# A change to a kernel

A Trainium2 kernel in raw Bass. Each change is traced through the code before it is run; then its result is given, and at the end why.

## The inputs

From the reference program:

~~~python
D_MODEL = 1024
BATCH = 1
SEQ = 256
DEPTH = 2
N_A_LAYERS = (DEPTH + 1) // 2
N_B_LAYERS = DEPTH // 2
DIFF_HEAD_DIM = 64
DIFF_V_DIM = 2 * DIFF_HEAD_DIM
DIFF_HEADS = D_MODEL // DIFF_V_DIM
MOBA_HEAD_DIM = 64
MOBA_HEADS = D_MODEL // MOBA_HEAD_DIM
MOBA_BLOCK = 256
MOBA_TOPK = 3
D_FF = 4 * D_MODEL
REL_BUCKETS = 32
REL_MAX_DIST = 128
REL_HEADS = 2 * DIFF_HEADS
Q_BLOCK = 128
DEEPNORM_ALPHA = (2 * DEPTH) ** 0.25
DEEPNORM_BETA = (8 * DEPTH) ** -0.25
LN_EPS = 1e-5
N_MIXERS = 2
N_HEADS = 16
HEAD_DIM = 64
ATTN_WIDTH = N_HEADS * HEAD_DIM
NSA_KV_GROUPS = 4
NSA_Q_PER_GROUP = N_HEADS // NSA_KV_GROUPS
CMP_BLOCK = 32
CMP_STRIDE = 16
CMP_HIDDEN = 2 * HEAD_DIM
SLC_BLOCK = 64
SLC_TOPK = 16
WINDOW = 512
FORCE_SCORE = 1.0e4
NSA_IN_COLS = ATTN_WIDTH + 6 * NSA_KV_GROUPS * HEAD_DIM + 3 * N_HEADS
FOX_IN_COLS = 3 * ATTN_WIDTH + N_HEADS
FOX_F_BIAS_INIT = 3.0
ROPE_THETA = 10000.0
PEER_HEADS = 8
PEER_N_KEYS = 128
PEER_N_EXPERTS = PEER_N_KEYS * PEER_N_KEYS
def setup_inputs(seed=0):
    out = dict(first_inputs(seed))
    for name, value in second_inputs(seed + 1).items():
        if name != "x":
            out[name + "_2"] = value
    return out
def setup_inputs(seed=0):
    import zlib
    import numpy as np
    out = dict(_drawn_inputs(seed))
    spreads = {}
    factors = {'lam_a': 8.0,
     'subln_a': 8.0,
     'l0_attn_norm_2': 6.565,
     'l0_cmp_pe_k_2': 8.0,
     'l0_cmp_pe_v_2': 8.0,
     'l0_ffn_norm_2': 8.0,
     'l0_peer_wq_2': 3.946,
     'l0_peer_keys_2': 3.954,
     'l0_peer_u_2': 4.386,
     'l0_peer_v_2': 3.958,
     'l1_attn_norm_2': 6.081,
     'l1_f_bias_2': 4.15,
     'l1_ffn_norm_2': 8.0,
     'l1_peer_wq_2': 4.276,
     'l1_peer_keys_2': 4.287,
     'l1_peer_u_2': 4.701,
     'l1_peer_v_2': 4.228,
     'final_norm_2': 2.791}
    for name, (base, spread) in spreads.items():
        noise = np.random.default_rng([zlib.crc32(name.encode()), seed]).standard_normal(out[name].shape)
        drawn = base * np.exp(spread * noise) if base else spread * noise
        out[name] = __import__('jax').numpy.asarray(drawn.astype(out[name].dtype))
    for name, factor in factors.items():
        out[name] = (out[name] * factor).astype(out[name].dtype)
    return out
~~~

## The kernel

This version passes the check below. Parts that the changes do not touch are left out, as marked.

~~~python
from contextlib import ExitStack
import math
import numpy as np
import concourse.bass as bass
from concourse import mybir
F32 = mybir.dt.float32
F32R = mybir.dt.float32r
U32 = mybir.dt.uint32
ALU = mybir.AluOpType
ACT = mybir.ActivationFunctionType
AX = mybir.AxisListType
P = 128
SEQ = 256
TILES = SEQ // P
D = 1024
KT = D // P
D_FF = 4 * D
NC = 512
PANEL = KT * NC
HD = 64
# ... lines 21 to 30 left out
GROUPS, PER_GROUP = 4, 4
CMP_BLOCK, CMP_STRIDE = 32, 16
N_CMP = (SEQ - CMP_BLOCK) // CMP_STRIDE + 1
CW = 16
CMP_KT = CMP_BLOCK * HD // P
# ... lines 36 to 39 left out
MLP_CH = D_FF // NC
PCOLS = 3 * D
LINE = 384
SEQUENCE = (["in0"] * 6 + ["out0"] * 2 + ["mlp0"] * 16 + ["in1"] * 6 + ["out1"] * 2 + ["mlp1"] * 16
            + ["nsa"] * 5)
N_PANELS = len(SEQUENCE)
FIRST = {name: SEQUENCE.index(name) for name in SEQUENCE}
CMP, NSA_OUT, WQ0, FOX, WQ1 = (N_PANELS + n for n in (0, 4, 6, 10, 18))
# ... lines 48 to 51 left out
BATCHES = HEADS // BATCH
FRONT_BANKS, SHADOW_BANKS = range(2, 8), range(2, 6)
def in_batch(kind, t, b):
    return [f"{kind}{b}{x}" for x in ("ab" if kind == "S" else ("a", "ab")[t])]
SOURCES = ("selected", "window")
NSA_BATCHES = len(SOURCES) * GROUPS
MIDDLE = [["A0", "A1", "T0", "T1"],
          ["T2", "T3", "D0", "E0"],
          ["H0", "S0a", "S0b", "!E0"],
          ["H1", "S1a", "S1b", "P0a", "!E1", "B0", "B1"],
          ["H2", "G0", "G1", "S2a", "S2b", "P1a", "O0", "!E2", "C0"],
          ["H3", "S3a", "S3b", "P2a", "O1", "!E3"],
          ["G2", "c0", "S4a", "S4b", "P3a", "O2", "!m", "!E4", "!x", "G3"],
# ... lines 65 to 73 stand in the diff
        names = in_batch("S", t, i) if i < NSA_BATCHES else []
        names = names + ([f"O{i - 2}"] if i >= 2 else [])
        names = names + (in_batch("P", t, i - 1) if 1 <= i <= NSA_BATCHES else [])
        plan.append((6 + i, names))
    return plan + [(16, ["o0", "o1"]), (17, ["u0"]), (18, ["u1"])]
def fox_plan(t):
    plan = [(2, ["x0", "x1"]), (3, ["f", "q0"]), (4, ["q1", "Q0"]), (5, ["c", "k0", "Q1"]),
            (6, ["k1", "K0"]), (7, ["v0", "K1"]), (8, ["v1"])]
    for i in range(BATCHES + 2):
        names = in_batch("S", t, i) if i < BATCHES else []
        names = names + ([f"O{i - 2}"] if i >= 2 else [])
        names = names + (in_batch("P", t, i - 1) if 1 <= i <= BATCHES else [])
        plan.append((9 + i, names))
    return plan + [(15, ["o0", "o1"]), (16, ["u0"]), (17, ["u1"])]
# ... lines 88 to 91 left out
STAGES = [("middle", -20, list(enumerate(MIDDLE))),
# ... lines 93 to 96 left out
ORDER = [(stage, name) for stage, _, plan in STAGES for _, names in plan for name in names if name[0] != "!"]
NUMBER = {key: n for n, key in enumerate(ORDER)}
N_MIDDLE = sum(key[0] == "middle" for key in ORDER)
BANK = [FRONT_BANKS[n % len(FRONT_BANKS)] if n < N_MIDDLE else SHADOW_BANKS[n % len(SHADOW_BANKS)]
        for n in range(len(ORDER))]
# ... lines 102 to 108 stand in the diff
USES = [key for key in ORDER if key[1][0] in "wqkvuH" and key not in IN_ROWS]
SOFTENED = [(stage, int(name[1])) for stage, name in ORDER if name[0] == "O"]
NORM_NUMBER = {("nsa", 0): 1, ("nsa", 1): 2, ("fox", 0): 3, ("ffn1", 0): 4, ("fox", 1): 5, ("ffn1", 1): 6}
def panel_source(key):
    stage, name = key
    if name[0] == "H":
        return CMP + int(name[1])
    if stage in ("middle", "nsa1"):
        return NSA_OUT + int(name[1])
    base = {"route0": WQ0, "route1": WQ1}.get(stage[:-1], FOX)
    return base + WEIGHTS[name[0]] + int(name[1])
LATE_RANKS = [24, 25, 26, 27, 35, 36, 37, 38]
CHOSEN = [[(0, 1), (1, 3), (3, P_HEADS)]] + [[(0, P_HEADS // 2), (P_HEADS // 2, P_HEADS)]] * 3
CHOICES = {"route00": [-1, 1, 7], "route01": [28, 40], "route10": [28, 40], "route11": [28, 40]}
def ranked_at(stage, begin, head):
# ... lines 124 to 130 left out
def piece_of(window, slot):
    return pieces_before(window) + sum(first * TOPK <= slot for first, _ in CHOSEN[window])
# ... lines 133 to 148 left out
CONSTS = {"ident": P, "causal": S_COLS, "upto": TILES * SEQ, "rcos": TILES * HD, "rsin": TILES * HD,
          "cbias": TILES * CW, "cmask": TILES * CW, "bdmask": 8, "iota": TOPK}
# ... lines 151 to 165 left out
def shape_constants():
    c = np.zeros((P, C_COLS), np.float32)
    def put(name, a):
        at, w = C_AT[name]
# ... lines 170 to 177 left out
    half = HD // 2
# ... lines 179 to 225 left out
def over(base, dims):
    return bass.AP(base.tensor, base.offset, [list(base.ap[0])] + [list(d) for d in dims])
def build(nc, x, panels, gains, consts, line_consts, rel_bias, lam, subln, small, fbias, keys, u0, v0, u1, v1, out,
# ... lines 229 to 231 left out
    with ExitStack() as ctx:
        def sb(name, shape, dt=F32):
            return ctx.enter_context(nc.sbuf_tensor(name, shape, dt))
        def sem(name):
            return ctx.enter_context(nc.semaphore(name))
# ... lines 237 to 265 left out
        with ExitStack() as as_float32:
            ring, scratch, pj, Z = [as_float32.enter_context(nc.sbuf_tensor(name, shape, F32)) for name, shape in (
# ... lines 268 to 276 left out
        def const(name, parts=P):
            at, w = C_AT[name]
            return cst[0:parts, at:at + w]
# ... lines 280 to 282 left out
        ident = const("ident")
# ... lines 284 to 286 left out
        class Cut:
            def __init__(self, at=0, region=None):
                self.at, self.region = at, Z if region is None else region
            def __call__(self, *dims, dt=None, parts=P):
                n = int(np.prod(dims))
                a = self.region[0:parts, self.at:self.at + n]
# ... lines 293 to 304 left out
        stage = [z(TILES, 2, P) for _ in range(2)]
        qkT = [z(SEQ + CW + SEQ) for _ in range(2)]
        turned_qk = [over(a, [[SEQ + CW, 2], [1, SEQ]]) for a in qkT]
        S = [z(2, S_COLS) for _ in range(2)]
        PT = [z(2, S_COLS) for _ in range(2)]
        otmp = [z(4 * P) for _ in range(2)]
        z = Cut(0)
        cmp_s = z(TILES, HEADS, CW)
        kcT = z(GROUPS, 2, CW)
        bd = z(2, 8, HD)
        cmp_pt = z(TILES, 2, P)
        blk = [z(CMP_KT, 2, CW) for _ in range(4)]
        hid_act = [z(2 * P, parts=2 * CW) for _ in range(2)]
        hidT = z(2 * GROUPS, CW)
        hv = z(GROUPS, P)
        assert z.at <= HI_AT
        z = Cut(0)
        rot = [z(2 * GROUPS * HD) for _ in range(2)]
        z = Cut(att_at)
        assert att_at == HI_AT
        z.at += 2 * PANEL + KT * SEQ
        hb = z(TILES, NC)
# ... lines 327 to 341 left out
        urow = [z(D) for _ in range(RING)]
        vrow = [z(D) for _ in range(RING)]
        diag = [z(P) for _ in range(RING)]
        squares = Z[:, Z_WORDS - TILES * P:]
        in_rows = [Z[:, at * D:at * D + PANEL] for at in (RING // 2, RING, RING + RING // 2)]
        z = Cut(0, ring.rearrange("p s d -> p (s d)"))
        vrow += [z(D) for _ in range(WIDE - RING)]
        z = Cut(0, o[:, 1, :])
        diag += [z(P) for _ in range(WIDE - RING)]
# ... lines 351 to 355 left out
        z.at = keys_at
# ... lines 357 to 365 left out
        tokT = o[:, 1, :].rearrange("p (a b) -> p a b", a=KT)
# ... lines 367 to 382 left out
        landed = [[sem(f"panel{s}_half{half}_landed") for half in range(2)] for s in range(2)]
        panel_used = sem("panel_used")
        in_rows_landed = [sem(f"panel_in_rows{n}_landed") for n in range(len(IN_ROWS))]
# ... lines 386 to 429 left out
        bank_filled = sem("bank_filled")
        act_emptied = sem("act_emptied")
        dve_emptied = sem("dve_emptied")
# ... lines 433 to 470 left out
        def merged(stages):
            due = [(next(steps), n, steps) for n, steps in enumerate(stages)]
            while due:
                tick, n, steps = min(due, key=lambda d: d[:2])
# ... lines 475 to 477 left out
        def shadow_bank(key):
            return ps[:, BANK[NUMBER[key]], :]
        def block_of(key):
            return 0 if key[0] in ("middle", "fox0") else 1, int(key[1][1]), 2
        def softened(key):
            return SOFTENED.index((key[0], int(key[1][1]))) + 1
        def soft_of(key):
            t, i, depth = block_of(key)
# ... lines 486 to 488 left out
        def soft_turned(key):
            t, i, depth = block_of(key)
# ... lines 491 to 493 left out
        def filled(eng, key):
            eng.wait_ge(bank_filled, NUMBER[key] + 1)
        def emptied(eng, key):
            eng.wait_ge(dve_emptied if by_dve(key) else act_emptied, EMPTIED[key])
        block = ctx.enter_context(nc.Block())
        @block.sync
        def _(sp):
            sp.dma_start(h[:, :, :], x.rearrange("(t p) d -> p t d", p=P)).then_inc(first_loaded, 16)
            def load(n, half, slot):
                at = slice(half * PANEL // 2, (half + 1) * PANEL // 2)
                sp.dma_start(ring[:, slot, at], panels[n, :, at]).then_inc(landed[slot][half], 16)
            for s in range(2):
                if s == 1:
                    sp.wait_ge(landed[0][1], 16)
                for half in range(2):
                    load(s, half, s)
            pairs = N_PANELS // 2
            with sp.Fori(1, pairs) as i:
                for s in range(2):
                    for half in range(2):
                        sp.wait_ge(panel_used, i * 4 + (2 * s - 3 + half))
                        load(i * 2 + s, half, s)
            for n in range(2 * pairs, N_PANELS):
                for half in range(2):
                    sp.wait_ge(panel_used, 2 * n - 3 + half)
                    load(n, half, n % 2)
            def load_in_rows(n):
                sp.dma_start(in_rows[n], panels[panel_source(IN_ROWS[n])]).then_inc(in_rows_landed[n], 16)
            for i, key in enumerate(USES):
                n = N_PANELS + i
                if i < 2:
                    sp.wait_ge(panel_used, 2 * (n - 1))
                else:
                    filled(sp, USES[i - 2])
                sp.dma_start(ring[:, n % 2, :], panels[panel_source(key)]).then_inc(landed[n % 2][0], 16)
                if key == ("middle", "H3"):
                    load_in_rows(1)
                    load_in_rows(2)
                elif key == ("middle", "u1"):
                    filled(sp, ("middle", "C1"))
                    load_in_rows(0)
            for t in range(TILES):
                sp.wait_ge(final_ready, t + 1)
                sp.dma_start(out[t * P:(t + 1) * P, :], xn[:, t, :]).then_inc(out_landed, 16)
            sp.wait_ge(out_landed, 16 * TILES)
        @block.tensor
        def _(pe):
            phase = Phases(pe)
            mm, tr = nc.tensor.matmul, nc.tensor.transpose
            def transposed(turn, t):
                src = {"h": h, "xn": xn, "o": o}[TURNED[turn]]
                for kt in range(KT):
# ... lines 546 to 548 left out
                    last = tr(ps[:, 4 + 2 * t + kt // 4, at:at + P], src[:, t, kt * P:(kt + 1) * P], ident)
# ... lines 550 to 554 left out
            def idle(n, to=7):
                for _ in range(n):
                    mm(ps[:, to, :], zero[:, :], const("upto"), start=True, stop=True)
# ... lines 558 to 561 left out
            def three(out, lhs, rhs, start, stop):
                (a, b), (c, d) = lhs, rhs
                mm(out, b, c, start=start, stop=False)
                mm(out, a, d, start=False, stop=False)
                return mm(out, a, c, start=False, stop=stop)
            def tokens(k, t):
                return [a[:, k, t * P:(t + 1) * P] for a in (xT, xT_lo)]
            def project(first, split, count, done, begin=None):
                def one(i2, u, leads=False, begin=None):
                    slot = (first + u) % 2
                    parts = ring_hi[:, slot, :], ring_lo[:, slot, :]
                    pe.wait_ge(proj_read, i2 * 2 + (2 * (done + u) + 2))
                    for t in range(TILES):
                        if leads and t > 0:
                            second_tile()
                        for k in range(KT):
                            if leads:
                                turned(t, k)
                            if t == 0 and k % (KT // CHUNKS) == 0:
                                pe.wait_ge(lo_ready, i2 * CHUNKS + (CHUNKS * (split + u) + k * CHUNKS // KT + 1))
# ... lines 582 to 604 left out
            def project_out(first, done):
                for t in range(TILES):
                    for u in range(2):
                        slot = (first + u) % 2
                        parts = ring_hi[:, slot, :], ring_lo[:, slot, :]
# ... lines 610 to 613 left out
                        for k in range(KT):
                            if u == 0:
                                turned(t, k)
                            if t == 0 and k % (KT // CHUNKS) == 0:
                                pe.wait_ge(lo_ready, CHUNKS * (first + u) + k * CHUNKS // KT + 1)
# ... lines 619 to 761 left out
                        last = block(2 * MLP_CH - 1, hT[1], k, 1, n, stop=k == 3)
                    last.then_inc(down_done, 1)
                pe.drain().then_inc(panel_used, 2)
            def bank(key):
                last = held_before(NUMBER[key], BANK[NUMBER[key]])
                if last is not None:
                    emptied(pe, ORDER[last])
                return shadow_bank(key)
            def late_panel(key):
                if key in IN_ROWS:
                    pe.wait_ge(in_rows_landed[IN_ROWS.index(key)], 16)
                    return in_rows[IN_ROWS.index(key)]
                n = N_PANELS + USES.index(key)
                pe.wait_ge(landed[n % 2][0], 16 * (n // 2 + 1))
                return ring[:, n % 2, :]
            def expert_slice(tick):
                for n in range(tick * SLICE, (tick + 1) * SLICE):
                    slot, s = n % SLOTS, v_place(n)
                    if n in SUMMED:
                        continue
                    if slot == 0 and n > 0:
# ... lines 783 to 785 left out
                    for c in range(2):
                        last = mm(ps[:, c, :], diag[s], vrow[s][:, c * NC:(c + 1) * NC],
                                  start=slot == 0, stop=slot == SLOTS - 1 or n == SUMMED[-1] - 1)
                    last.then_inc(v_used, 1)
            def turn_half(key, src):
                to, b = bank(key), int(key[1][1])
                for k in range(4):
                    last = tr(to[:, k * P:(k + 1) * P], src[:, (4 * b + k) * P:(4 * b + k + 1) * P], ident)
                last.then_inc(bank_filled, 1)
            def turn_projected(key, blocks):
                emptied(pe, (key[0], key[1].lower()))
                to = bank(key)
# ... lines 798 to 807 stand in the diff
                    yield begin + tick
                    for name in names:
                        key = stage, name
                        if name[0] == "y":
                            if key == ("route00", "y0"):
# ... lines 813 to 815 left out
                        elif name[0] == "i":
                            emptied(pe, (stage, "y1"))
                            w, b, to = late_panel((stage, "i0")), int(name[1]), bank(key)
                            for k in range(KT):
                                at = k * NC + b * NC // 2
                                last = mm(to[:, 0:NC // 2], tokT[:, k, :], w[:, at:at + NC // 2], start=k == 0, stop=k == KT - 1)
                            last.then_inc(bank_filled, 1)
                        elif name[0] == "j":
                            b = int(name[1])
                            emptied(pe, (stage, f"i{b}"))
                            to = bank(key)
                            for j in range(2):
                                last = tr(to[:, j * P:(j + 1) * P], wqT[:, 2 * b + j, :], ident)
                            last.then_inc(bank_filled, 1)
                        elif name[0] == "w":
                            emptied(pe, (stage, "y1"))
                            project_late(key)
# ... lines 833 to 835 left out
                        else:
                            i, blocks, turned = int(name[1]), *((2, "j") if name[0] == "t" else (4, "W"))
                            emptied(pe, (stage, f"{turned}{i}"))
                            pe.wait_ge(keys_landed, 16 * (layer + 1))
                            to = bank(key)
                            for j in range(blocks):
                                last = mm(to[:, j * P:(j + 1) * P], wqT[:, blocks * i + j, :], keysT[:, blocks * i + j, :],
                                          start=True, stop=True)
                            last.then_inc(bank_filled, 1)
            def turn_shares(key):
                t, i, depth = block_of(key)
                pe.wait_ge(soft_ready, softened(key))
                to, at = bank(key), BATCH * P * "ab".index(key[1][2])
                for j in range(BATCH):
                    last = tr(to[:, j * P:(j + 1) * P], soft_of(key)[:, at + j * P:at + (j + 1) * P], ident)
                last.then_inc(bank_filled, 1)
            def weigh(key, values):
                t, i, depth = block_of(key)
                emptied(pe, (key[0], in_batch("P", t, i)[-1]))
                to = bank(key)
                for j in range(BATCH):
                    for kb in range(t + 1):
                        last = mm(to[:, j * HD:(j + 1) * HD], soft_turned(key)[:, j * (t + 1) + kb, :], values[j][kb],
                                  start=kb == 0, stop=kb == t)
# ... lines 860 to 866 stand in the diff
                    m, keys_of, to = "ab".index(key[1][2]), (t + 1) * P, bank(key)
                    own = slice(m * HD, (m + 1) * HD)
                    for j in range(BATCH // 2):
                        last = mm(to[:, j * keys_of:(j + 1) * keys_of], turned_q[t][own, g * BATCH // 2 + j, :],
                                  turned_k[own, source, g, 0:keys_of], start=True, stop=True)
                    last.then_inc(bank_filled, 1)
                elif kind == "P":
                    turn_shares(key)
                else:
                    at = KV_AT + (3 + 2 * source) * GROUPS * HD + g * HD
                    kept = PCOLS - (2 - source) * GROUPS * HD + g * HD
                    if t == 1:
# ... lines 879 to 891 stand in the diff
                    last = tr(to[:, j * P:(j + 1) * P], a, ident)
                last.then_inc(bank_filled, 1)
            def middle(stage, begin, plan):
                pe.wait_ge(proj_read, 2 * AHEAD + 2 * done)
                for tick, names in plan:
                    yield begin + tick
                    for name in names:
                        key, kind, i = (stage, name), name[0], int(name[1]) if name[1].isdigit() else 0
                        idle(BETWEEN.get(name, 0), 0)
                        if NUMBER.get(key) == 2:
                            pe.wait_ge(gate_exps_ready, 1)
                        if kind in "AB":
                            t = "AB".index(kind)
                            pe.wait_ge(roped, 2 * i + t + 1)
                            turn_four(key, [pj[:, t, (4 * i + j) * P:(4 * i + j + 1) * P] for j in range(4)])
                        elif kind in "DE":
                            n = 4 + 2 * "DE".index(kind) + i
                            pe.wait_ge(twinned, n + 1)
                            turn_four(key, [twin[n][:, g, :] for g in range(GROUPS)])
                        elif kind == "T":
                            pe.wait_ge(twinned, i // 2 * 2 + 2)
                            turn_four(key, [twin[i // 2 * 2 + t][:, i % 2 * 2 + g, :] for g in range(2) for t in range(TILES)])
                        elif kind == "H":
                            w = late_panel(key)
                            emptied(pe, (stage, f"T{i}"))
                            to = bank(key)
                            for a in range(CMP_KT):
                                last = mm(to[0:2 * CW, 0:2 * P], blk[i][:, a], over(w[:, a * P:], [[CMP_KT * P, 2], [1, P]]),
                                          start=a == 0, stop=a == CMP_KT - 1)
                            last.then_inc(bank_filled, 1)
                        elif kind == "G":
                            emptied(pe, (stage, f"H{i}"))
                            to = bank(key)
                            for g in range(2):
                                last = tr(to[:, g * 2 * CW:(g + 1) * 2 * CW], hid_act[i % 2][:, g * P:(g + 1) * P],
                                          const("ident", 2 * CW)[:, 0:2 * CW])
                            last.then_inc(bank_filled, 1)
                        elif kind == "C":
                            emptied(pe, (stage, f"G{2 * i + 1}"))
                            to = bank(key)
                            for g in range(GROUPS):
                                if i == 0:
                                    last = mm(to[:, g * CW:(g + 1) * CW], sw("w2k")[:, g * P:(g + 1) * P], hidT[:, g, :],
                                              start=True, stop=True)
                                else:
                                    last = mm(to[:, g * HD:(g + 1) * HD], hv[:, g, :], sw("w2v")[:, g * HD:(g + 1) * HD],
                                              start=True, stop=True)
                            last.then_inc(bank_filled, 1)
                        elif kind == "c":
                            emptied(pe, (stage, "B1"))
                            emptied(pe, (stage, "C0"))
                            to = bank(key)
                            for t in range(TILES):
                                for pair in range(PAIRS):
                                    at = (t * PAIRS + pair) * 2 * CW
                                    last = mm(to[:, at:at + 2 * CW], turned_q[t][:, pair, :], kcT[:, pair // 2, :, :],
                                              start=True, stop=True)
                            last.then_inc(bank_filled, 1)
# ... lines 950 to 952 left out
                        elif kind == "e":
                            emptied(pe, (stage, "X0"))
                            emptied(pe, (stage, "C1"))
                            to = bank(key)
                            mm(to, cmp_pt[:, i // 2, i % 2, :], bd[:, i % 2, :, :], start=True, stop=True)\
# ... lines 958 to 964 stand in the diff
                    yield begin + tick
                    for name in names:
                        (nsa_out if name[0] in "ou" else nsa_batch)((stage, name))
            def fox_scores(key, t):
                b, m, keys = int(key[1][1]), "ab".index(key[1][2]), (t + 1) * P
                own, to = slice(m * HD, (m + 1) * HD), bank(key)
                for j in range(BATCH // 2):
                    pair = b * BATCH // 2 + j
                    at, one = to[:, j * keys:(j + 1) * keys], m * HD + 2 * pair + m
                    mm(at, qT[t][own, pair, :], kT[own, pair, 0:keys], start=True, stop=False)
                    last = mm(at, over(ident[own, one:one + 1], [[0, P]]), cT[own, 0:keys], start=False, stop=True)
                last.then_inc(bank_filled, 1)
            def fox(stage, t, begin, plan):
                for tick, names in plan:
                    yield begin + tick
                    for name in names:
# ... lines 981 to 984 left out
                        elif kind == "f":
                            emptied(pe, (stage, "x1"))
                            to = bank(key)
                            for k in range(KT):
                                last = mm(to[:, 0:HEADS], tokT[:, k, :], sw("wf")[:, k * HEADS:(k + 1) * HEADS],
                                          start=k == 0, stop=k == KT - 1)
                            last.then_inc(bank_filled, 1)
                        elif kind in "qkv":
                            project_late(key)
# ... lines 994 to 996 left out
                        elif kind == "c":
                            pe.wait_ge(logf_ready, t + 1)
                            to = bank(key)
# ... lines 1000 to 1004 left out
                            last.then_inc(bank_filled, 1)
# ... lines 1006 to 1031 left out
            for (step, arg), meets in zip(SCHEDULE, MEETS):
                if step == "lines":
                    mm(ps[0:HEADS, 0, 0:LINE], rb[:, :], onehot, start=True, stop=True).then_inc(line_done, 1)
# ... lines 1035 to 1056 left out
            steps = Ticks(beside())
# ... lines 1058 to 1062 left out
        def _(act):
# ... lines 1064 to 1069 left out
            def upper(first, rel, i4=0, steps=range(CHUNKS)):
                slot = (first + rel) % 2
                for c in steps:
                    if c % 2 == 0:
                        act.wait_ge(landed[slot][c // 2], i4 * 8 + 16 * ((first + rel) // 2 + 1))
                    copy(ring_hi[:, slot, c * CH:(c + 1) * CH],
                         ring[:, slot, c * CH:(c + 1) * CH]).then_inc(hi_ready, 1)
# ... lines 1077 to 1135 left out
            def evict_out(first, t, u):
# ... lines 1137 to 1140 left out
                copy(pj[:, t, u * NC:(u + 1) * NC], ps[:, 2 * u + t, :]).then_inc(proj_read, 1)
# ... lines 1142 to 1222 left out
            def expert_gates(tick):
# ... lines 1224 to 1235 left out
                for s in range(SLICE):
# ... lines 1237 to 1243 left out
                    f(diag[v_place(n)], ident, ACT.Copy, scale=own[:, s:s + 1]).then_inc(diag_ready, 1)
# ... lines 1245 to 1292 left out
            def copy_shares(key):
                t, i, depth = block_of(key)
                if i >= depth:
                    filled(act, (key[0], f"O{i - depth}"))
                at = 4 * "ab".index(key[1][2])
                copy_bank(key, soft_turned(key)[:, at:at + 4, :], fours(key))
            def soft_exps(stage, i):
                key = stage, in_batch("S", 0, i)[-1]
                t, _, depth = block_of(key)
                keys_of = (t + 1) * P
                if i >= 2:
                    emptied(act, (stage, f"O{i - 2}"))
# ... lines 1305 to 1309 left out
            def middle(stage, begin, plan):
# ... lines 1311 to 1313 left out
                for tick, names in plan:
                    yield begin + tick
                    for name in names:
                        key, kind, i = (stage, name), name[0], int(name[1]) if name[1].isdigit() else 0
                        if kind in "AB":
                            copy_bank(key, turned_q["AB".index(kind)][:, 4 * i:4 * i + 4, :], fours(key))
                        elif kind in "DE":
                            copy_bank(key, turned_k[:, "DE".index(kind), :, i * P:(i + 1) * P], fours(key))
                        elif kind == "H":
                            if i >= 2:
                                filled(act, (stage, f"G{i - 2}"))
                            filled(act, key)
                            f(hid_act[i % 2], shadow_bank(key)[0:2 * CW, 0:2 * P], ACT.Gelu_apprx_tanh)\
                                .then_inc(act_emptied, 1)
                        elif kind == "X":
                            copy_bank(key, cmp_pt.rearrange("p a b c -> p (a b) c"), fours(key))
                        elif kind == "P":
                            copy_shares(key)
                        elif kind == "o":
                            copy_bank(key, tokT[:, 4 * i:4 * i + 4, :], fours(key))
                        elif name == "!x":
# ... lines 1335 to 1340 left out
            def nsa(stage, begin, plan):
                for tick, names in plan:
                    yield begin + tick + 1
                    for name in names:
                        key, kind, i = (stage, name), name[0], int(name[1])
                        if kind == "o":
                            copy_bank(key, tokT[:, 4 * i:4 * i + 4, :], fours(key))
# ... lines 1348 to 1441 left out
            steps = Ticks(beside())
# ... lines 1443 to 1448 left out
        def _(dve):
# ... lines 1450 to 1641 left out
            def rotate(t, at, heads):
                half = HD // 2
# ... lines 1644 to 1764 left out
            def route(stage, layer, t, begin, plan):
                window = TILES * layer + t
                for head in range(P_HEADS):
                    yield ranked_at(stage, begin, head)
                    emptied(dve, (stage, f"t{head}" if stage == "route00" and head < 2 else f"s{head // 2}"))
                    rank_head(head, ksc[:, 2 * head:2 * head + 2, :])
                    dve.drain()
                    for piece, (lo, hi) in enumerate(CHOSEN[window]):
# ... lines 1773 to 1777 left out
            def soften(key):
                t, i, depth = block_of(key)
                keys_of = (t + 1) * P
                m, heads = "ab".index(key[1][2]), BATCH // 2
                a = over(soft_of(key)[:, m * keys_of:], [[2 * keys_of, heads], [1, keys_of]])
                if i >= depth:
                    filled(dve, (key[0], in_batch("P", t, i - depth)[-1]))
                filled(dve, key)
                v.scalar_tensor_tensor(out=a, in0=over(shadow_bank(key), [[keys_of, heads], [1, keys_of]]),
                                       scalar=SCALE,
                                       in1=over(const("causal")[:, t * P:], [[0, heads], [1, keys_of]]),
                                       op0=ALU.mult, op1=ALU.add).then_inc(dve_emptied, 1)
                dve.drain()
                last = v.tensor_reduce(over(peaks[i % 2][:, m:], [[2, heads]]), a, AX.X, ALU.max, negate=True)
                if key[1] == in_batch("S", t, i)[-1]:
# ... lines 1793 to 1799 stand in the diff
                dve.drain()
                gate_at = (1 + source) * HEADS + g * BATCH
                v.tensor_tensor(share[:, :], share[:, :], gates[:, t, gate_at:gate_at + BATCH], ALU.mult)
                dve.drain()
                acc = gathered_mix[t][:, at:at + BATCH * HD]
                if t == 0 and source == 0:
                    v.tensor_tensor(over(acc, [[HD, BATCH], [1, HD]]), over(shadow_bank(key), [[HD, BATCH], [1, HD]]),
                                    over(share[:, :], [[1, BATCH], [0, HD]]), ALU.mult).then_inc(dve_emptied, 1)
                    return
                for j in range(BATCH):
                    own = slice(j * HD, (j + 1) * HD)
                    last = v.scalar_tensor_tensor(out=acc[:, own], in0=shadow_bank(key)[:, own], scalar=share[:, j:j + 1],
                                                  in1=acc[:, own], op0=ALU.mult, op1=ALU.add)
                last.then_inc(dve_emptied, 1)
            def add_out(key):
                t, i, depth = block_of(key)
                filled(dve, key)
                a = h[:, t, i * NC:(i + 1) * NC]
                v.tensor_tensor(a, shadow_bank(key), a, ALU.add).then_inc(dve_emptied, 1)
            def cmp_start():
                v.tensor_reduce(zf[:, 0], cmp_s, AX.X, ALU.max)
                dve.drain()
                v.tensor_tensor(cmp_s, cmp_s, over(zf[:, 0], [[HEADS, TILES], [1, HEADS], [0, CW]]), ALU.subtract)\
                    .then_inc(cmp_logits, 1)
            def cmp_shares():
                dve.wait_ge(cmp_exps, 1)
                for t in range(TILES):
                    a = cmp_s[:, t]
                    v.tensor_tensor(a, a, over(const("cmask")[:, t * CW:(t + 1) * CW], [[0, HEADS], [1, CW]]), ALU.mult)
# ... lines 1829 to 1837 left out
                v.tensor_tensor(cmp_s, cmp_s, over(zf[:, 0], [[HEADS, TILES], [1, HEADS], [0, CW]]), ALU.mult)\
                    .then_inc(cmp_ready, 1)
            def middle(stage, begin, plan):
                yield begin
                for a in blk:
                    v.memset(a, 0.0)
                v.memset(hidT, 0.0)
# ... lines 1845 to 1850 left out
                for tick, names in plan:
                    yield begin + tick
                    for name in names:
                        key, kind, i = (stage, name), name[0], int(name[1]) if name[1].isdigit() else 0
                        if kind == "T":
                            filled(dve, key)
                            for half in range(2):
                                own = slice(half * HD, (half + 1) * HD)
                                last = v.tensor_tensor(over(blk[i][own], [[CW, 2], [2 * CW, CMP_KT], [1, N_CMP]]),
                                                       over(shadow_bank(key)[own, half:], [[SEQ, 2], [2, CMP_KT], [CMP_STRIDE, N_CMP]]),
                                                       over(sw("pe")[own, 2 * i * CMP_KT:], [[CMP_KT, 2], [1, CMP_KT], [0, N_CMP]]),
                                                       ALU.add)
                            last.then_inc(dve_emptied, 1)
                        elif kind == "G":
                            filled(dve, key)
                            last = v.tensor_copy(hidT[:, 2 * i:2 * i + 2, 0:N_CMP],
                                                 over(shadow_bank(key), [[3 * CW, 2], [1, N_CMP]]))
                            if i >= 2:
                                dve.drain()
                                g = 2 * (i - 2)
                                last = v.tensor_copy(hv[:, g:g + 2, :].rearrange("p g (a b) -> p g a b", a=8),
                                                     over(hidT[:, GROUPS + g, :], [[CW, 2], [0, 8], [1, CW]]))
                            last.then_inc(dve_emptied, 1)
                        elif name == "C0":
                            filled(dve, key)
                            for m in range(2):
                                own = slice(m * HD, (m + 1) * HD)
                                last = v.tensor_copy(kcT[own, :, m, :], shadow_bank(key)[own, 0:GROUPS * CW]
                                                     .rearrange("p (a b) -> p a b", a=GROUPS))
                            last.then_inc(dve_emptied, 1)
                        elif name == "C1":
                            filled(dve, key)
                            for g in range(GROUPS):
                                c, k = g // 2, (g % 2) * PER_GROUP
                                last = v.tensor_tensor(bd[:, c, k:k + PER_GROUP, :],
                                                       over(shadow_bank(key)[:, g * HD:], [[0, PER_GROUP], [1, HD]]),
                                                       over(const("bdmask")[:, k:k + PER_GROUP], [[1, PER_GROUP], [0, HD]]),
                                                       ALU.mult)
                            last.then_inc(dve_emptied, 1)
                        elif kind == "c":
                            filled(dve, key)
                            for t in range(TILES):
                                last = v.scalar_tensor_tensor(
                                    out=cmp_s[:, t], in0=over(shadow_bank(key)[:, t * HEADS * CW:], [[CW, HEADS], [1, CW]]),
                                    scalar=SCALE,
                                    in1=over(const("cbias")[:, t * CW:(t + 1) * CW], [[0, HEADS], [1, CW]]),
# ... lines 1897 to 1903 left out
                        elif kind == "e":
                            filled(dve, key)
                            a = gathered_mix[i // 2][:, i % 2 * NC:(i % 2 + 1) * NC]
                            if i // 2 == 0:
                                dve.drain()
                                v.tensor_tensor(a, shadow_bank(key), a, ALU.add).then_inc(dve_emptied, 1)
                            else:
                                v.tensor_copy(a, shadow_bank(key)).then_inc(dve_emptied, 1)
                            dve.drain()
                        elif kind == "S":
# ... lines 1914 to 1920 stand in the diff
                            norm_late(0, "ffn0", xn_ready)
            def nsa(stage, begin, plan):
                for tick, name in added_late(plan):
                    yield begin + tick
                    if name[0] == "S":
                        soften((stage, name))
                    elif name[0] == "O":
# ... lines 1928 to 1932 left out
            def fox(stage, t, begin, plan):
# ... lines 1934 to 1936 left out
                for tick, name in added_late(plan):
                    yield begin + tick
                    for name in (name,):
                        key, kind, i = (stage, name), name[0], int(name[1]) if len(name) > 1 else 0
                        if kind == "f":
                            a, b = zf[:, 0, t, :], zf[:, 1, t, :]
                            filled(dve, key)
                            v.tensor_tensor(a, shadow_bank(key)[:, 0:HEADS], fb_row[:, :], ALU.add).then_inc(dve_emptied, 1)
# ... lines 1945 to 2034 left out
            steps = Ticks(beside())
# ... lines 2036 to 2045 left out
        def _(pool):
# ... lines 2047 to 2084 left out
            for (step, arg), meets in zip(SCHEDULE, MEETS):
                if step == "attend":
                    stage_pairs(arg)
                elif step == "dense" and arg == "in0":
                    for slot in range(2):
                        pool.wait_ge(landed[slot][1], 16)
# ... lines 2091 to 2121 left out
def kernel(**inputs):
# ... lines 2123 to 2133 left out
    parts = []
# ... lines 2135 to 2150 left out
    panels = np.concatenate(parts)
# ... lines 2152 to 2178 left out
~~~

## The check

Each version is built for the chip and then run in the instruction-level simulator with its race detector on. The run must end, and the outputs must be finite and agree with the reference within bounds. A version can fail by a data race, a semaphore race, a deadlock, NaN or inf, wrong values, a read of memory that it has not written, or a refusal by the build. The simulator fills memory that was never written with NaN and refuses most reads of bytes that still belong to an earlier tile.

## Change 1, to the kernel above

~~~diff
--- before.py
+++ after.py
@@ -65,9 +65,9 @@
           ["S5a", "S5b", "P4a", "O3", "!n", "!E5", "C1"],
           ["S6a", "S6b", "P5a", "O4", "!E6", "X0"],
           ["S7a", "S7b", "P6a", "O5", "!E7", "e0", "e1"],
-          ["P7a", "O6"], ["O7"],
-          ["o0", "o1"], ["u0", "u1", "!r"], ["e2", "e3", "D1", "E1"]]
-BETWEEN = {"c0": 1, "S4a": 1, "P3a": 1, "S5a": 1, "P4a": 1, "P5a": 1, "S6a": 1, "S7a": 1, "P6a": 3, "P7a": 1, "o0": 2, "u0": 1}
+          ["P7a", "O6", "o0", "O7"], ["a0", "o1", "a1"],
+          ["u0", "u1", "!r"], ["e2", "e3", "D1", "E1"]]
+BETWEEN = {"c0": 1, "S4a": 1, "P3a": 1, "S5a": 1, "P4a": 1, "P5a": 1, "S6a": 1, "S7a": 1, "P6a": 3, "P7a": 1}
 def nsa_plan(t):
     plan = []
     for i in range(NSA_BATCHES + 2):
@@ -102,7 +102,7 @@
 def held_before(n, bank):
     return max((m for m in range(n) if BANK[m] == bank), default=None)
 def by_dve(key):
-    return key[1][0] in ("TGCceSOu" if key[0] == "middle" else "fSOu")
+    return key[1][0] in ("TGCceSOau" if key[0] == "middle" else "fSOu")
 EMPTIED = {key: sum(by_dve(k) == by_dve(key) for k in ORDER[:n + 1]) for n, key in enumerate(ORDER)}
 WEIGHTS = {"w": 0, "i": 0, "q": 0, "k": 2, "v": 4, "u": 6}
 IN_ROWS = [("route00", name) for name in ("i0", "w2", "w3")]
@@ -798,10 +798,10 @@
                 for j in range(4):
                     last = tr(to[:, j * P:(j + 1) * P], blocks[:, j, :], ident)
                 last.then_inc(bank_filled, 1)
-            def project_late(key):
-                w, to = late_panel(key), bank(key)
-                for k in range(KT):
-                    last = mm(to, tokT[:, k, :], w[:, k * NC:(k + 1) * NC], start=k == 0, stop=k == KT - 1)
+            def project_late(key, panel=None, steps=range(KT)):
+                w, to = late_panel(panel or key), bank(key)
+                for k in steps:
+                    last = mm(to, tokT[:, k, :], w[:, k * NC:(k + 1) * NC], start=k == steps[0], stop=k == steps[-1])
                 last.then_inc(bank_filled, 1)
             def route(stage, layer, t, begin, plan):
                 for tick, names in plan:
@@ -860,7 +860,7 @@
                 last.then_inc(bank_filled, 1)
             def nsa_batch(key):
                 t, i, depth = block_of(key)
-                source, g = divmod(i, GROUPS)
+                g, source = divmod(i, len(SOURCES))
                 kind = key[1][0]
                 if kind == "S":
                     emptied(pe, ("middle", f"E{t}"))
@@ -879,13 +879,16 @@
                         pe.wait_ge(v_kept, 1)
                     weigh(key, [[pj[:, 0, at:at + HD], pj[:, 0, kept:kept + HD]][:t + 1]] * BATCH)
             def nsa_out(key):
-                t = block_of(key)[0]
+                t, i, depth = block_of(key)
                 if key[1][0] == "o":
-                    emptied(pe, (key[0], f"O{NSA_BATCHES - 1}"))
+                    emptied(pe, (key[0], f"O{NSA_BATCHES // 2 * (i + 1) - 1}"))
+                    if t == 0:
+                        emptied(pe, (key[0], f"e{i}"))
                     turn_half(key, gathered_mix[t])
                 else:
-                    emptied(pe, (key[0], "o1"))
-                    project_late(key)
+                    half = {"a": range(KT // 2), "u": range(KT // 2 if t == 0 else 0, KT)}[key[1][0]]
+                    emptied(pe, (key[0], "o0" if key[1][0] == "a" else "o1"))
+                    project_late(key, (key[0], f"u{i}"), half)
             def turn_four(key, sources):
                 to = bank(key)
                 for j, a in enumerate(sources):
@@ -958,7 +961,7 @@
                                 .then_inc(bank_filled, 1)
                         elif kind in "SPO":
                             nsa_batch(key)
-                        elif kind in "ou":
+                        elif kind in "oau":
                             nsa_out(key)
             def nsa(stage, begin, plan):
                 for tick, names in plan:
@@ -1793,7 +1796,7 @@
                     last.then_inc(peak_ready, 1)
             def add_batch(key):
                 t, i, depth = block_of(key)
-                source, g = divmod(i, GROUPS)
+                g, source = divmod(i, len(SOURCES))
                 share, at = shares[i % 2], g * BATCH * HD
                 filled(dve, key)
                 v.reciprocal(share[:, :], totals[i % 2][:, :])
@@ -1914,7 +1917,7 @@
                             soften(key)
                         elif kind == "O":
                             add_batch(key)
-                        elif kind == "u":
+                        elif kind in "au":
                             add_out(key)
                         elif name == "!r":
                             dve.drain()
~~~

### Trace

1. Hunks in order.
 - `MIDDLE`: `o0` moves between `O6` and `O7`; new keys `a0`, `a1`; `BETWEEN` loses its `o0` and `u0` idles. This renumbers `ORDER`, `BANK` and `EMPTIED`.
 - `by_dve`: `a` counts on `dve_emptied` in the middle stage.
 - `project_late`: takes a panel key and a range of k.
 - `nsa_batch` and `add_batch`: i now splits as `g, source = divmod(i, 2)`.
 - `nsa_out`: new waits, and half projections through `a` and `u`.
 - Dispatch: PE takes `"oau"`; DVE sends `"au"` to `add_out`.

2. Do the `EMPTIED` counts match the engines? The tail order is P7a, O6, o0, O7, a0, o1, a1, u0, u1, e2, e3, D1, E1. DVE handles O6, O7, a0, a1, u0, u1, e2, e3 in list order, each with one `dve_emptied`. ACT handles P7a, o0, o1, D1, E1. `by_dve` holds lowercase `a`, so uppercase `A0` stays with ACT, whose `copy_bank` takes it. The counts agree.

3. Can the banks or waits form a cycle? With six front banks, u0 reuses O6's bank, a1 reuses P7a's, u1 reuses o0's, and e2 reuses O7's. Each holder is emptied by work that stands earlier in the list. o0 waits for `O3` (8 // 2 * 1 - 1 = 3) and `e0`; o1 waits for `O7` and `e1`. All precede it on PE, and DVE needs nothing later to finish them. No cycle is found.

4. Panels: `late_panel("u0")` is called for a0 and again for u0. `USES` contains no `a`, so the panel index and `16 * (n // 2 + 1)` are unchanged. The next load into that slot goes through `filled(sp, USES[i - 2])`, the count of u0 itself, which follows a0 on PE. Both reads finish before the slot is overwritten.

5. The split sum: a0 takes k = 0..3 with start at 0 and stop at 3; u0 at t = 0 takes k = 4..7 with start at 4 and stop at 7. They use different banks and both are added to `h`. `tokT[:, 0:4]` comes from o0's copy and a0 waits on `emptied(o0)`; u0 waits on `o1`. At t = 1 the range starts at 0, so u covers all eight. Each product is counted once. Operands are the same SBUF and PSUM kinds as before.

6. Is `h` ordered between a0 and u0 on DVE? `add_out` does `v.tensor_tensor(a, shadow_bank(key), a, ALU.add)`. a0 writes `h[:, 0, 0:512]`; u0 reads and writes it with a1 between; likewise u0 lies between a1 and u1. The waits are `filled(dve, key)` on PE's counter, and PE does not wait for a0's emptying before filling u0 (step 3), so no semaphore completes a0 first. No `dve.drain()` is printed between them; the next is `!r`. The Trainium skill's VectorE page says its DRAIN does not make a same-engine read-after-write safe, but that one intervening DVE op removed the staleness measured. One op does intervene here. Whether the detector accepts that, or whether other stages put a drain between those ticks, is not shown. This stays a possible race.

7. The batch order. Before, source = i // 4 and g = i % 4; now g = i // 2 and source = i % 2:
 - i = 0: g 0, source 0; i = 1: g 0, source 1.
 - i = 2, 3: g 1; i = 4, 5: g 2.
 - i = 6: g 3, source 0; i = 7: g 3, source 1.
 PE and DVE split i alike, so scores, values and gates (`gate_at = (1 + source) * HEADS + g * BATCH`) match. K for both sources exists: S waits for `E0`, and D0 is copied before it on ACT. At t = 1 the order of additions is free, as e2 and e3 copy into `gathered_mix[1]` first.

8. What does t = 0 do with the first write? `if t == 0 and source == 0:` makes `acc` the product alone, an overwrite, and returns. Columns are `at = g * 256`. The overwrites are now O0 (0..255), O2 (256..511), O4 (512..767) and O6 (768..1023).

9. Where do e0 and e1 fall? The unchanged row is `["S7a", "S7b", "P6a", "O5", "!E7", "e0", "e1"]`, and the next is `["P7a", "O6", "o0", "O7"]`. The DVE loop runs `for tick, names in plan` and then `for name in names`, so its order is O5, e0, e1, O6, O7. Kind `e` with i // 2 == 0 does `v.tensor_tensor(a, shadow_bank(key), a, ALU.add)`. e0 adds to columns 0..511, whose groups 0 and 1 are complete at O3: correct. e1 adds to 512..1023. Group 2 is complete at O5, but columns 768..1023 have had no batch written yet.

10. Follow those columns. Under the old split O3 (source 0, g 3) had written them before e1. Now e1 reads older contents there and adds the compressed branch. Then O6 has i = 6, source 0, g 3, and overwrites 768..1023; O7 adds the window branch. The compressed share for heads 12 to 15 of tile 0 is lost on every schedule. It is not zero in general, because later tokens of tile 0 see complete 32-token blocks. The loss passes through o1, the output panel, `h`, the norm and expert routing to the output.

11. Does e1's early read fail by itself? Its bytes belong to `gathered_mix[0]`, whose definition is left out, so whether earlier stages wrote them cannot be settled. Any stale value is overwritten by O6, so it does not itself reach o1, which waits for `emptied(O7)` and `emptied(e1)`. o0 reads only 0..511, already complete.

12. Weighing: the lost contribution is certain and follows from printed lines. The undrained `h` addition could be reported sooner as a data race, and the early read by e1 could be refused if the bytes were never written, but both depend on lines or rules not shown. The forecast is finite but wrong output.

Verdict before the run: it gives wrong values (chance of passing: 4 in 100).

### Result

The version failed with a data race.

~~~text
RaceCondition: Single-core race (core 0)
READ(h) without proper synchronization with prior op WRITE(h) which is DVE instruction #683, but this READ is only synchronized with DVE instructions through #682.
Prior Instruction I-11037 : DVE TensorTensor wait:S[bank_filled]>=58 out=[dt.float32@h_set:[[2048, 128], [1, 512]]] in=[dt.float32@ps_set+2560:[[4096, 128], [1, 512]], dt.float32@h_set:[[2048, 128], [1, 512]]] op=AluOpType.add  update:S[dve_emptied]++1
Current Instruction I-11041 : DVE TensorTensor wait:S[bank_filled]>=61 out=[dt.float32@h_set:[[2048, 128], [1, 512]]] in=[dt.float32@ps_set+1024:[[4096, 128], [1, 512]], dt.float32@h_set:[[2048, 128], [1, 512]]] op=AluOpType.add  update:S[dve_emptied]++1
~~~

## Trying a fix

Step 6 found it: the message's write of `h` at wait 58 is `a0` from bank 5; the read at wait 61 is `u0` from bank 2. `u0` and `u1` need a drain. Step 10's loss also stands: `e1` must follow `O6`, which overwrites its columns.

~~~diff
--- before.py
+++ after.py
@@ -65,6 +65,6 @@
           ["S5a", "S5b", "P4a", "O3", "!n", "!E5", "C1"],
           ["S6a", "S6b", "P5a", "O4", "!E6", "X0"],
-          ["S7a", "S7b", "P6a", "O5", "!E7", "e0", "e1"],
-          ["P7a", "O6", "o0", "O7"], ["a0", "o1", "a1"],
+          ["S7a", "S7b", "P6a", "O5", "!E7", "e0"],
+          ["P7a", "O6", "e1", "o0", "O7"], ["a0", "o1", "a1"],
           ["u0", "u1", "!r"], ["e2", "e3", "D1", "E1"]]
 BETWEEN = {"c0": 1, "S4a": 1, "P3a": 1, "S5a": 1, "P4a": 1, "P5a": 1, "S6a": 1, "S7a": 1, "P6a": 3, "P7a": 1}
@@ -1919,4 +1919,6 @@
                             add_batch(key)
                         elif kind in "au":
+                            if kind == "u":
+                                dve.drain()
                             add_out(key)
                         elif name == "!r":
~~~

The drain completes `a0` and `a1` before either `u` reads `h`. With `e1` between `O6` and `O7`, the overwrite comes first, and the drains around `e1` order all three additions. Only P7a, O6 and e1 change numbers and banks; their new holders X0, S7a and S7b stand earlier, so no cycle appears. The remaining risk is a left-out line that relies on the old place of `e1` or on when `tokT` is free. Chance of passing: 83 in 100.

The patched version passed the check.

The run bears out the two mends together; neither was tested alone, so it does not show by itself that `e1` had to move, and nothing ran on a chip. The patch cures the race and keeps the split projections and the new batch order. The cause's "`u0` and `u1` need a drain" asks for too much: both `a` additions precede `u0` on the Vector engine, so its drain covers `a1` too. The drain before `u1` adds order that these pairs do not need.

## Why change 1 failed

The rule is the check's: issue order on the Vector engine does not order a read after a write. A drain supplies the order; the Trainium skill's PSUM page says that it waits for the engine to go fully idle. Before the change each half of `h` got one addition in this stage's tail, so no such pair existed.

The second fault's rule is that an overwrite must precede every addition to its columns. The old split let `O3` write the last group before `e1`.

Harm from the race on a chip is unclear. The VectorE page forbids relying on the pipeline flush, yet reports that one intervening op removed the staleness it measured, and `a1` intervenes here. The lost sum would be wrong on a chip too.

The trace in hindsight. Step 6 found the right pair, the missing wait and the missing drain, then ended "This stays a possible race". The VectorE page's remark about one op reports a measurement on silicon; it is no ordering between the instructions. The printed code showed the convention: `dve.drain()` stands before dependent operations in `add_batch`, `cmp_start` and the `e` branch, and none stands between `a0` and `u0`.

Step 12 then ranked the lost sum first. A race is raised when `u0` executes, while wrong values appear only when the outputs are compared.

Steps 9 and 10 hold by the code, but no run showed their effect: the race stopped the first version, and the patched version has `e1` between `O6` and `O7`. The bank reuse in step 3 recounts correctly for the version it traced.

To carry over. When a change splits one accumulation into two read-modify-writes of the same bytes on the Vector engine, look for a drain or a completed wait between the pair; another op between them does not order them for this checker. When it reorders batches, check that each overwrite still comes before every addition to its columns.
